# A change to a kernel

A Trainium2 kernel in Tile. Each change is traced through the code before it is run; then its result is given, and at the end why.

## The inputs

From the reference program:

~~~python
D_MODEL = 2048
BATCH = 1
SEQ = 256
DEPTH = 1
GRID_W = 64
CTX_LEN = 256
EPS = 1e-6
ATT_HEADS = 16
ATT_KV_HEADS = 4
ATT_GROUP = ATT_HEADS // ATT_KV_HEADS
ATT_HEAD_DIM = 128
ATT_WIDTH = ATT_HEADS * ATT_HEAD_DIM
ATT_KV_WIDTH = ATT_KV_HEADS * ATT_HEAD_DIM
WINDOW = 128
Q_BLOCK = 128
ROPE_BASE = 10000.0
HG_HEADS = 16
HG_EXPAND = 128
HG_HEAD_V = 128
HG_FDIM = HG_HEADS * HG_EXPAND
HG_VDIM = HG_HEADS * HG_HEAD_V
CHUNK = 64
LB_REST_INIT = 1.5
N_BRANCH = 2
OFF_ATT_Q = 0
OFF_ATT_K = OFF_ATT_Q + ATT_WIDTH
OFF_ATT_V = OFF_ATT_K + ATT_KV_WIDTH
OFF_ATT_G = OFF_ATT_V + ATT_KV_WIDTH
OFF_HG_Q = OFF_ATT_G + ATT_WIDTH
OFF_HG_FF = OFF_HG_Q + HG_FDIM
OFF_HG_FB = OFF_HG_FF + HG_FDIM
OFF_HG_I = OFF_HG_FB + HG_FDIM
OFF_HG_G = OFF_HG_I + HG_VDIM
OFF_MERGE = OFF_HG_G + HG_VDIM
IN_COLS = OFF_MERGE + N_BRANCH * D_MODEL
kernel_name = 'hybrid_hgrn2_swa_sink_block'
_drawn_inputs = setup_inputs
def setup_inputs(seed: int = 0) -> dict:
    key = jax.random.key(seed)
    ks = jax.random.split(key, 17)
    f32 = jnp.float32
    nrm = lambda k, shape: jax.random.normal(k, shape, dtype=f32)
    return {
        'x': nrm(ks[0], (BATCH, SEQ, D_MODEL)),
        'c': nrm(ks[1], (BATCH, D_MODEL)),
        'ctx': nrm(ks[2], (BATCH, CTX_LEN, D_MODEL)),
        'c_ctx': nrm(ks[3], (D_MODEL,)),
        'w_ada': nrm(ks[4], (DEPTH, D_MODEL, 3 * D_MODEL)) * (0.5 * D_MODEL ** -0.5),
        'b_ada': nrm(ks[5], (DEPTH, 3 * D_MODEL)) * 0.02,
        'norm_gain': 1.0 + 0.02 * nrm(ks[6], (DEPTH, D_MODEL)),
        'w_in': nrm(ks[7], (DEPTH, D_MODEL, IN_COLS)) * D_MODEL ** -0.5,
        'b_merge': nrm(ks[8], (DEPTH, N_BRANCH, D_MODEL)) * 0.02,
        'lb_logits_fwd': (0.1 * nrm(ks[9], (DEPTH + 1, HG_FDIM))).at[-1].add(LB_REST_INIT),
        'lb_logits_bwd': (0.1 * nrm(ks[10], (DEPTH + 1, HG_FDIM))).at[-1].add(LB_REST_INIT),
        'hgrn_norm_gain': 1.0 + 0.02 * nrm(ks[11], (DEPTH, HG_VDIM)),
        'w_o_hgrn': nrm(ks[12], (DEPTH, HG_VDIM, D_MODEL)) * HG_VDIM ** -0.5,
        'sink_logits': nrm(ks[13], (DEPTH, ATT_HEADS)) * 0.5,
        'w_o_attn': nrm(ks[14], (DEPTH, ATT_WIDTH, D_MODEL)) * ATT_WIDTH ** -0.5,
        'w_out': nrm(ks[15], (DEPTH, D_MODEL, D_MODEL)) * D_MODEL ** -0.5,
        'final_norm_gain': 1.0 + 0.02 * nrm(ks[16], (D_MODEL,)),
    }
def setup_inputs(seed=0):
    import zlib
    import numpy as np
    out = dict(_drawn_inputs(seed))
    spreads = {}
    factors = {'ctx': 6.502,
     'c_ctx': 3.121,
     'b_ada': 5.965,
     'norm_gain': 8.0,
     'b_merge': 21.596,
     'lb_logits_fwd': 2.936,
     'lb_logits_bwd': 2.984,
     'hgrn_norm_gain': 39.943,
     'sink_logits': 8.0,
     'final_norm_gain': 8.418}
    for name, (base, spread) in spreads.items():
        noise = np.random.default_rng([zlib.crc32(name.encode()), seed]).standard_normal(out[name].shape)
        drawn = base * np.exp(spread * noise) if base else spread * noise
        out[name] = jnp.asarray(drawn.astype(out[name].dtype))
    for name, factor in factors.items():
        out[name] = (out[name] * factor).astype(out[name].dtype)
    return out
~~~

## The kernel

This version passes the check below. Parts that the changes do not touch are left out, as marked.

~~~python
from contextlib import ExitStack
import concourse.bass as bass
import concourse.tile as tile
from concourse import mybir
from concourse._compat import with_exitstack
F32 = mybir.dt.float32
F32R = mybir.dt.float32r
U8 = mybir.dt.uint8
AF = mybir.ActivationFunctionType
ALU = mybir.AluOpType
PSUM = bass.MemoryType.PSUM
P = 128
D = 2048
T = 256
KT = D // P
HD = 128
# ... lines 17 to 19 left out
C_Q, C_K, C_V, C_G = 0, 2048, 2560, 3072
C_HQ, C_FF, C_FB, C_HI, C_HG = 5120, 7168, 9216, 11264, 13312
C_MA, C_MB = 15360, 17408
# ... lines 23 to 29 left out
def block_kernel(ctx: ExitStack, tc: tile.TileContext, x, c, cx, c_ctx, w_ada, b_ada, norm_gain, w_in,
# ... lines 31 to 33 left out
    def pl(name, bufs=1, **kw):
        return tc.tile_pool(name=name, bufs=bufs, **kw)
    few = ctx.enter_context(pl("few", side="right"))
    fp = ctx.enter_context(pl("fp", side="right"))
    pad = ctx.enter_context(pl("pad"))
    base = ctx.enter_context(pl("base"))
    wp = ctx.enter_context(pl("wp"))
    pj = ctx.enter_context(pl("pj", 4, space=PSUM))
    ps = ctx.enter_context(pl("ps", 1, space=PSUM))
    dram = ctx.enter_context(pl("dram", space=bass.MemoryType.DRAM))
    def row_bcast(src, n):
        return bass.AP(src.tensor, src.offset, [[0, P], [1, n]])
    def wload(w, row0, nk, col0, ncol, rp=None):
        raw = (rp or wp).tile([P, 1024], F32, tag="raw", name="raw", bufs=8 if rp else 4)
        rv = raw[:, : len(col0) * nk * ncol].rearrange("p (g k c) -> p g k c", g=len(col0), k=nk)
        for g, co in enumerate(col0):
            nc.sync.dma_start(rv[:, g], w[row0: row0 + nk * P, co: co + ncol].rearrange("(k p) c -> p k c", p=P))
        return raw, rv
    def wchunk(w, row0, nk, col0, ncol):
        cl = col0 if isinstance(col0, tuple) else (col0,)
        raw, rv = wload(w, row0, nk, cl, ncol)
        h = wp.tile([P, 1024], F32R, tag="wh", name="wh", bufs=3)
# ... lines 56 to 69 left out
    def proj_tok_g(w, col0, src, toks):
        banks = [bank() for _ in toks]
        for k0 in range(0, KT, 2):
            h, lo = wchunk(w, k0 * P, 2, col0, 512)
            for i, t in enumerate(toks):
                for j in range(2):
                    mm3(banks[i], src(k0 + j, t), (h[:, j, :], lo[:, j, :]), k0 + j == 0, k0 + j == KT - 1)
            yield len(toks) * 6 * 512
        return banks
    def result(g):
        while True:
            try:
                next(g)
            except StopIteration as e:
                return e.value
    def proj_tok(*a):
        return result(proj_tok_g(*a))
    def proj_col_chunk(banks, ch, k0, ntok, nk=4, j0=0):
        h, lo = ch
        for i in range(2):
            cs = slice(i * P, (i + 1) * P)
            for j in range(j0, j0 + nk):
                kt = k0 + j
                mm3(banks[i][:, :ntok], (h[:, j, cs], lo[:, j, cs]), (xH[:, kt, :ntok], xL[:, kt, :ntok]),
                    kt == 0, kt == KT - 1)
    def proj_col_g(w, col0):
        banks = [bank() for _ in range(2)]
        for k0 in range(0, KT, 4):
            proj_col_chunk(banks, wchunk(w, k0 * P, 4, col0, 256), k0, 512)
            yield 24 * 512
        return banks
    def proj_col_x_g(w, col0):
        banks = [bank() for _ in range(2)]
        for k0 in range(0, KT, 4):
            h, lo = wchunk(w, k0 * P, 4, col0, 256)
            for i in range(2):
                cs_ = slice(i * P, (i + 1) * P)
                for j in range(4):
                    kt = k0 + j
                    def both():
                        pe.matmul(banks[i].rearrange("p (a t) -> p a t", a=2), h[:, j, cs_], xHL[:, :, kt, :T],
                                  start=kt == 0, stop=kt == KT - 1)
                    if kt == 0:
                        both()
                    pe.matmul(banks[i][:, :T], lo[:, j, cs_], xH[:, kt, :T], start=False, stop=False)
                    if kt:
                        both()
            yield 24 * T
        return banks
    def halves_sum(bank_, tag, bufs):
        o = base.tile([P, 512], F32, tag=tag, name="hsum", bufs=bufs)
        act.activation(o[:, :T], bank_[:, T:], AF.Copy)
        dve.tensor_tensor(o[:, :T], bank_[:, :T], o[:, :T], op=ALU.add)
        return o[:, :T]
# ... lines 124 to 129 left out
    xHL = base.tile([P, 2, KT, 512], F32R, tag="xHL", name="xHL")
# ... lines 131 to 136 left out
        return f"al{turn[0] + 1}"
    def rstd_of(ss, n, rs):
        w = ss.shape[1]
        pool.tensor_scalar(rs, ss, 1.0 / n, EPS, op0=ALU.mult, op1=ALU.add)
        pool.tensor_tensor(rs, rs, mhalf[:, :w], op=ALU.pow)
# ... lines 142 to 149 stand in the diff
                dve.tensor_scalar(acc, wr[:, j, :], cc, None, op0=ALU.mult)
            else:
                dve.scalar_tensor_tensor(acc, wr[:, j, :], cc, acc, op0=ALU.mult, op1=ALU.add)
    def gate_end(acc, g):
        tq = ps.tile([P, 512], F32, tag="o" if g == 2 else "tp", name="tqg")
        for q in range(4):
            pe.transpose(tq[:, q * P: (q + 1) * P], acc[:, q * P: (q + 1) * P], ident)
# ... lines 157 to 160 left out
    def forget(banks, d, h0, F):
        for i in range(2):
            sg = base.tile([P, 512], F32, tag="sm", name="sg", bufs=3)
            act.activation(sg, banks[i], AF.Sigmoid)
            dve.tensor_scalar(F[:, i, :], sg, lbc[:, 2 + d, h0 + i: h0 + i + 1],
                              lbc[:, d, h0 + i: h0 + i + 1], op0=ALU.mult, op1=ALU.add)
    cg = pad.tile([P, KT], F32, name="cg")
    gcol = few.tile([P, KT], F32, name="gcol")
    gate_rows = dram.tile([KT, P], F32, name="gate_rows")
    F_dr = [[dram.tile([P, 1024], F32, name=f"F{d}_{n}") for n in range(8)] for d in range(2)]
    v_dr = [[dram.tile([P, 1024], F32, name=f"v{g}_{t}") for t in range(2)] for g in range(4)]
# ... lines 172 to 178 stand in the diff
        mod = st.tile([P, 2, KT, 2], F32, name="mod")
        rows = st.tile([48, P], F32, name="rows")
        rows2 = st.tile([80, P], F32, name="rows2")
        crow = st.tile([48, P], F32, name="crow")
        csig = st.tile([32, P], F32, name="csig")
        ssx = st.tile([P, 4], F32, name="ssx")
        ssy = st.tile([P, 4, 4], F32, name="ssy")
        rsx = st.tile([P, 4], F32, name="rsx")
        st.tile([P, 416], F32, name="space")
        X = st.tile([P, 4, D], F32, name="X")
        rv = lambda a: a.rearrange("(r p) -> r p", p=P)
        with tc.high_priority(3 * PRIO):
# ... lines 191 to 196 left out
            act.activation(csig, crow[:32], AF.Sigmoid)
            dve.tensor_tensor(crow[:32], csig, crow[:32], op=ALU.mult)
            tp = ps.tile([P, 512], F32, tag="tp", name="tp")
            pe.transpose(tp[:, :48], crow, ident[:48, :48])
            dve.tensor_copy(gcol, tp[:, 32:48])
            dve.tensor_copy(cg, tp[:, 0:16])
            pool.memset(cT, 0.0)
            dve.tensor_copy(cT[:, :, 0:2], tp[:, :32].rearrange("p (i k) -> p k i", i=2))
        nc.gpsimd.dma_start(rows[0:32, :], b_ada[0:4096].rearrange("(r p) -> r p", p=P))
        nc.gpsimd.dma_start(rows[32:48, :], rv(norm_gain))
        tp = ps.tile([P, 512], F32, tag="tp", name="tp")
        pe.transpose(tp[:, :48], rows, ident[:48, :48])
        dve.tensor_copy(cols[:, :48], tp[:, :48])
        dve.tensor_scalar(cols[:, 16:32], cols[:, 16:32], 1.0, None, op0=ALU.add)
        dgx = base.tile([P, 512], F32, tag="bb", name="dgx", bufs=2)
        ones = base.tile([P, 512], F32, tag="bb", name="onesx", bufs=2)[:, :P]
        pool.memset(ones, 1.0)
        rsb = fp.tile([P, 2, 512], F32, tag="acc", name="rsb")[:, 0, :]
        def turn_x(i):
            for n in range(4):
                junk = base.tile([P, 512], F32, tag="sm", name="junk", bufs=3)
# ... lines 218 to 220 left out
                else:
                    dve.scalar_tensor_tensor(junk, h, 1.0, h, op0=ALU.mult, op1=ALU.mult,
                                             accum_out=ssy[:, i, n: n + 1])
            with tc.high_priority(PRIO):
                dve.tensor_reduce(ssx[:, i: i + 1], ssy[:, i, :], mybir.AxisListType.X, ALU.add)
                rstd_of(ssx[:, i: i + 1], D, rsx[:, i: i + 1])
                dve.tensor_scalar(dgx[:, i * P: (i + 1) * P], ident, rsx[:, i: i + 1], None, op0=ALU.mult)
            for n in range(4):
# ... lines 229 to 232 left out
                if n % 2:
                    act.activation(blk, tk, AF.Copy)
                else:
                    dve.tensor_copy(blk, tk)
        def spread_rs():
            pr_ = ps.tile([P, 512], F32, tag="al2", name="prs")
            pe.matmul(pr_, ones, dgx, start=True, stop=True)
            with tc.high_priority(2 * PRIO):
                act.activation(rsb, pr_, AF.Copy)
        def modulation(k, n):
            w = n * P
            pa = ps.tile([P, 512], F32, tag="al1", name="pa")
            for k0 in range(0, KT, 4):
                rv_ = st.tile([P, 2, 4, 256], F32, tag="raw", name="raw", bufs=4)[:, :, :, :w]
                for s_ in range(2):
                    src = w_ada[k0 * P: (k0 + 4) * P, s_ * D + k * P: s_ * D + k * P + w]
# ... lines 249 to 253 left out
            part = base.tile([P, 512], F32, tag="bb", name="part", bufs=2)
# ... lines 255 to 260 left out
            tq = ps.tile([P, 512], F32, tag="tp", name="tq")
# ... lines 262 to 276 left out
            xm = base.tile([P, 512], F32, tag="sm", name="xm", bufs=3)
# ... lines 278 to 294 left out
            tb = ps.tile([P, 512], F32, tag="tp", name="tp")
# ... lines 296 to 310 left out
        def first_highs(u, n):
            tg, nb = FIRST[u % 3]
            f = [wp.tile([P, 1024], F32R, tag=tg_, name=tg_, bufs=3)[:, : n * 512] for tg_ in ("wh", "wl")]
# ... lines 314 to 350 left out
        def take(g, n):
            for _ in range(n):
                next(g, None)
        def rest(n):
            idle = ps.tile([P, 512], F32, tag="tp", name="idle")
# ... lines 356 to 365 left out
        with tc.manual_schedule(engines={mybir.EngineType.PE, mybir.EngineType.SP, mybir.EngineType.Activation,
                                         mybir.EngineType.DVE}):
            unit = modulation(*UNITS[0])
            for i in range(4):
                rest(8)
                take(unit, 1)
# ... lines 372 to 374 left out
            take(unit, 1)
            rest(4)
            take(unit, 9)
            rest(16)
            first = [(bank(), bank()), (bank(), bank()),
                     tuple(ps.tile([P, 512], F32, tag=tg, name="pf") for tg in ("o", "al2"))]
            plan = {0: 2, 2: 3, 3: 9}
            for u, (k, n) in enumerate(UNITS):
# ... lines 383 to 386 left out
                after = iter(())
# ... lines 388 to 391 left out
                for i, _ in enumerate(first_pieces(first, u, k, n)):
                    take(after, plan.get(i, 0))
                    if i == 3 and u + 1 < len(UNITS):
                        first_loads(u + 1, *UNITS[u + 1])
        with tc.manual_schedule(engines={mybir.EngineType.PE, mybir.EngineType.SP}):
            for b, (d, h0) in enumerate(((0, 0), (1, 0), (0, 2))):
                tg, nb = FIRST[b]
                ff = fp.tile([P, 2, 512], F32, tag=tg, name="ff", bufs=nb)
# ... lines 400 to 403 left out
        mkf = wp.tile([P, 1024], F32, tag="raw", name="mkf", bufs=4)[:, : 32 * len(LEVELS)]
# ... lines 405 to 410 left out
        return bank() if i < 4 else ps.tile([P, 512], F32, tag=("tp", "o", "al1", "al2")[i - 4], name="pm")
# ... lines 412 to 415 left out
    def run(g):
        for _ in g:
            pass
    def output_gate(g):
        bg = yield from proj_tok_g(w_in, C_HG + 512 * g, x_st, range(2))
        for t in range(2):
            sg = base.tile([P, 512], F32, tag="sm", name="sgg", bufs=3)
            act.activation(sg, bg[t], AF.Sigmoid)
            dve.tensor_tensor(sg, bg[t], sg, op=ALU.mult)
            nc.gpsimd.dma_start(hg_dr[g][:, t * 512: (t + 1) * 512], sg)
    def gates():
        for g in range(4):
            for k0 in range(0, KT, 2):
                gate_chunk(accT[:, 0, :], g, k0)
                yield
            gate_end(accT[:, 0, :], g)
        yield
        tg = ps.tile([P, 512], F32, tag="tp", name="tgr")
        pe.transpose(tg[:KT, :P], gcol, ident)
# ... lines 435 to 440 stand in the diff
            return sp.tile([P, 1024], F32, tag="T", name="T", bufs=2)
        def token_sums(g):
            def a(h, kh):
                return [X[:, 8 * kh + 4 * g: 8 * kh + 4 * g + 4, :].rearrange("p k (a h t) -> p k a h t", a=2, h=2)
                        [:, :, :, h, :].bitcast(F32) for X in (xH, xL)]
            def v(t):
                return t.rearrange("p (k a t) -> p k a t", k=4, a=2)
            def put(i, t):
                ks = slice(4 * g, 4 * g + 4)
                dst = [S[:, z, i, ks, :].rearrange("p k t -> p (k t)") for z in range(2)]
                act.activation(dst[0], t, AF.Copy)
                dve.tensor_tensor(dst[1], t, dst[0].bitcast(F32), op=ALU.subtract)
            def step(out, x_, y_, op):
# ... lines 454 to 456 left out
            step(v(p), a21[0], a22[0], ALU.add)
            step(v(q), a21[1], a22[1], ALU.add)
            step(p, p, q, ALU.add)
            put(0, p)
            step(v(q), v(p), a11[0], ALU.subtract)
            step(v(q), v(q), a11[1], ALU.subtract)
            put(1, q)
            for i, b in ((3, a12), (2, a22)):
                step(v(p), b[0], v(q), ALU.subtract)
                step(v(p), v(p), b[1], ALU.add)
# ... lines 467 to 489 left out
        def two(src):
            h = wp.tile([P, 1024], F32R, tag="wh", name="wh", bufs=3)
            lo = wp.tile([P, 1024], F32R, tag="wl", name="wl", bufs=3)
            with tc.high_priority(PRIO):
                act.activation(h, src, AF.Copy)
                dve.tensor_tensor(lo, src, h.bitcast(F32), op=ALU.subtract)
            return h, lo
        def quad_col(d, h0):
            co = (C_FF, C_FB)[d] + h0 * HD
            b = {n: wload(w_in, 1024 * (n[0] == "2"), 8, (co + HD * (n[1] == "2"),), HD)[0]
                 for n in ("11", "12", "22", "21")}
            m_ = [bank8() for _ in range(3)]
            into = {0: (0, True), 1: (1, True), 2: (0, False), 3: (1, False), 4: (0, False), 5: (2, True), 6: (0, False)}
            sg = [base.tile([P, 512], F32, tag="sm", name="sg", bufs=3) for _ in range(2)]
            s15 = fp.tile([P, 2, 512], F32, tag="F1", name="s15")
# ... lines 505 to 508 left out
            for (i, _, mv), src in zip(ORDER, combos(b)):
# ... lines 510 to 517 left out
                with tc.high_priority(2 * PRIO):
                    if i < 2:
                        act.activation(s15[:, i, :], m_[i], AF.Copy)
                    elif i == 2:
                        su = base.tile([P, 512], F32, tag="bb", name="su", bufs=2)
                        act.activation(su, m_[0], AF.Copy)
                    elif i == 3:
                        joined(m_[1], su, half(sg[1], 0))
                    elif i == 4:
                        joined(m_[0], s15[:, 1, :], half(sg[1], 1))
                    elif i == 5:
                        joined(m_[2], s15[:, 0, :], half(sg[0], 0))
                    else:
                        act.activation(half(sg[0], 1), pairs_of(m_[0][:, T:]), AF.Copy)
                        dve.tensor_tensor(half(sg[0], 1), pairs_of(m_[0][:, :T]), half(sg[0], 1), op=ALU.add)
            F = fp.tile([P, 2, 512], F32, tag="F0", name="F0", bufs=2)
            for i in (1, 0):
                act.activation(sg[i], sg[i], AF.Sigmoid)
# ... lines 536 to 541 stand in the diff
            sn = {}
            def add(o, x_, y_):
                dve.tensor_tensor(o, x_, y_, op=ALU.add)
            def done_with(i):
                def place(t, c):
                    return out[t][:, :, c * T: (c + 1) * T]
                with tc.high_priority(2 * PRIO):
                    if i < 2:
                        sn[i] = base.tile([P, 512], F32, tag="sm", name="sn", bufs=3)
                        act.activation(sn[i], m_[i], AF.Copy)
                    elif i == 2:
                        sn[2] = base.tile([P, 512], F32, tag="bb", name="sn", bufs=2)
                        add(sn[2], m_[2], sn[0])
                    elif i == 3:
                        sn[3] = base.tile([P, 512], F32, tag="bb", name="sn", bufs=2)
# ... lines 557 to 565 left out
            for s in range(2):
                b = {n: wload(w_in, 1024 * (n[0] == "2") + 512 * s, 4, (col0 + T * (n[1] == "2"),), T)[0]
                     for n in ("11", "12", "22", "21")}
                for (i, _, st_), src in zip(ORDER, combos(b)):
# ... lines 570 to 572 left out
                    for k in range(4):
                        sh, sl = [st_(4 * s + k)[:, z] for z in range(2)]
                        for z in range(2):
                            o = m_[i][:, z * T: (z + 1) * T]
                            pe.matmul(o, sh[:, z, :], h[:, k, :], start=s == 0 and k == 0 and z == 0, stop=False,
                                      skip_group_check=True)
                            pe.matmul(o, sh[:, z, :], lo[:, k, :], start=False, stop=False, skip_group_check=True)
                            pe.matmul(o, sl[:, z, :], h[:, k, :], start=False, stop=s == 1 and k == 3 and z == 1,
# ... lines 581 to 586 stand in the diff
            bv0 = proj_tok(w_in, C_HI, x_st, range(4))
            for g in range(2):
                token_sums(g)
            for t in range(2):
                vo = fp.tile([P, 2, 512], F32, tag="F0", name="vo", bufs=2)
                with tc.high_priority(2 * PRIO):
                    act.activation(vo[:, 0, :], bv0[t], AF.Copy)
# ... lines 594 to 605 stand in the diff
        if late is not None:
            pool.tensor_copy(bb[:, 0:1], late)
        nc.gpsimd.dma_start(bb, row_bcast(b_merge[row: row + 1, n * 512: (n + 1) * 512], 512))
        return bb
    hp = ctx.enter_context(pl("hg", reuse_waits="tile"))
    bH = hp.tile([P, KT, T], F32R, name="bH")
    bL = hp.tile([P, KT, T], F32R, name="bL")
# ... lines 613 to 615 left out
    def ctx_decay(F):
        rev = lambda a: bass.AP(a.tensor, a.offset + T - 2, [list(a.ap[0]), [-1, T - 1]])
        for d in range(2):
            e = base.tile([P, 512], F32, tag="sm", name="e", bufs=3).rearrange("p (h t) -> p h t", h=2)
            for i in range(2):
                if d == 0:
                    pool.memset(e[:, i, T - 1: T], 1.0)
                    dve.tensor_tensor_scan(rev(e[:, i, 0: T - 1]), rev(F[0][:, i, T + 1: 512]), zeros[:, : T - 1], 1.0,
                                           ALU.mult, ALU.add)
                else:
                    pool.memset(e[:, i, 0:1], 1.0)
                    dve.tensor_tensor_scan(e[:, i, 1:T], F[1][:, i, T: 511], zeros[:, : T - 1], 1.0, ALU.mult, ALU.add)
            dve.scalar_tensor_tensor(F[d][:, :, T:], F[d][:, :, T:], -1.0, e, op0=ALU.add, op1=ALU.mult)
    def pair(g, p, grp, F, banks_q):
        h0 = 4 * g + 2 * p
        v, vc, _ = grp
# ... lines 632 to 641 left out
        for i in range(2):
            qs = halves_sum(banks_q[i], "sm", 3)
            qi = qT[:, i * T: (i + 1) * T]
            act.activation(qi, qs, AF.Sigmoid)
            dve.tensor_tensor(qi, qi, qs, op=ALU.mult)
        dve.tensor_tensor(v3(A[:, 2, :]), v3(qT), F[0][:, :, 0:T], op=ALU.mult)
        dve.tensor_tensor(v3(A[:, 1, :]), v3(qT), F[1][:, :, 0:T], op=ALU.mult)
# ... lines 649 to 655 left out
        kslot = {1: Kmt[:, 0], 2: Kmt[:, 1], 4: fc[0], 8: Kmt[:, 0], 16: qk[:, 0], 32: F[0][:, :, :T], 64: accT[:, 1]}
        qslot = {1: fc[1], 2: accT[:, 1], 8: Kmt[:, 1], 16: qk[:, 1], 32: fc[0]}
        def copies(b):
            for slots, a in ((kslot, 0), (qslot, 1)):
                if b in slots:
                    dst, src = slots[b], mix(a, 3 - 2 * a, 0, 512, b)
                    if len(dst.shape) == 3:
                        for h in range(2):
                            act.activation(dst[:, h].rearrange("p (n two b) -> p n two b", two=2, b=b),
                                           mix(a, 3 - 2 * a, h * T, T, b), AF.Copy)
                    else:
                        act.activation(dst.rearrange("p (n two b) -> p n two b", two=2, b=b), src, AF.Copy)
        def cut(slot, t0, n):
            return slot[:, t0 // T, t0 % T: t0 % T + n] if len(slot.shape) == 3 else slot[:, t0: t0 + n]
        def level(al, c0, b):
# ... lines 671 to 685 left out
        def keep(al, c0, b):
            if b == 64:
                for c in range(2):
                    hf = slice(64 * c, 64 * c + 64)
# ... lines 690 to 698 left out
        def spread():
            for g in range(4):
                rows = slice(32 * g, 32 * g + 32)
                for z in range(2):
                    c0 = 32 * (g ^ z)
# ... lines 704 to 772 left out
        for al, c0, b in ((a3, 0, 8), (a3, P, 16), (a3, 2 * P, 32), (a4, 0, 64)):
# ... lines 774 to 779 left out
        KT = Kmt[:, 0, :]
        act.activation(KT, kt, AF.Copy)
        for al, c0, b in ((a3, 0, 8), (a3, P, 16), (a3, 2 * P, 32), (a4, 0, 64)):
# ... lines 783 to 787 left out
        for d in range(2):
            for i in range(2):
                c0 = (2 * d + i) * HD
                pe.matmul(own[:, c0: c0 + HD], KT[:, c0: c0 + HD], v[:, d, (2 * p + i) * HD: (2 * p + i + 1) * HD],
                          start=True, stop=True)
        for d in range(2):
            for i in range(2):
                c0 = (2 * d + i) * HD
# ... lines 796 to 815 left out
        for t in range(2):
            for i in range(2):
                dve.scalar_tensor_tensor(ot[:, t, i, :], ob[:, t, i, :], rs[:, 2 * t + i: 2 * t + i + 1],
                                         grp[2][:, t, (2 * p + i) * HD: (2 * p + i + 1) * HD],
                                         op0=ALU.mult, op1=ALU.mult)
        def turned():
            to = ps.tile([P, 2, 2, HD], F32, tag="tp", name="to")
# ... lines 823 to 825 left out
            for i in range(2):
# ... lines 827 to 829 left out
                act.activation(bH[:, h, :], tv, AF.Copy, scale=gc)
                dve.scalar_tensor_tensor(bL[:, h, :], tv, gc, bH[:, h, :].bitcast(F32), op0=ALU.mult, op1=ALU.subtract)
        done[:] = [turned]
    done = []
    STEP = 24 * 512
    def weave(g, filler):
        ahead = 0
        for want in g:
            ahead -= want * STEP
            while ahead < 0:
                got = next(filler, None)
# ... lines 841 to 843 left out
        run(filler)
    def alternate(g, filler, n):
        for _ in g:
            for _ in range(n):
                next(filler, None)
        run(filler)
    def load_values(g, grp):
        grp[:2] = [hp.tile([P, 2, 512], F32, tag=tg, name=tg) for tg in ("v", "vc")]
        for t in range(2):
            dv = v_dr[g][t].rearrange("p (a c) -> p a c", a=2)
            for z in (1, 0):
                nc.gpsimd.dma_start(grp[z][:, t, :], dv[:, z, :])
    def load_gate(g, grp):
        grp[2] = hp.tile([P, 2, 512], F32, tag="gate", name="gate")
        nc.gpsimd.dma_start(grp[2].rearrange("p t c -> p (t c)"), hg_dr[g])
    def merge_out(row, n):
        bm = yield from proj_tok_g(w_in, (C_MA, C_MB)[row] + n * 512, x_st, range(2))
        bb = bias_row(row, n)
        for t in range(2):
            sg = base.tile([P, 512], F32, tag="sm", name="sgm", bufs=3)
            dve.tensor_tensor(sg, bm[t], bb, op=ALU.add)
            act.activation(sg, sg, AF.Sigmoid)
            nc.gpsimd.dma_start((ma_dr, mb_dr)[row][n][:, t * 512: (t + 1) * 512], sg)
    def rope(dst, src, t):
        cos = cs[:, K_COS + t * HD: K_COS + (t + 1) * HD].unsqueeze(1).to_broadcast([P, 4, HD])
        dve.tensor_tensor(dst, src.rearrange("p (h d) -> p h d", h=4), cos, op=ALU.mult)
        tmp = base.tile([P, 4, 2, 2, 32], F32, tag="bb", name="rt", bufs=2)
        sv = src.rearrange("p (h a s d) -> p h a s d", h=4, a=2, s=2)
        sn = cs[:, K_SIN + t * HD: K_SIN + (t + 1) * HD].rearrange("p (a s d) -> p a s d", a=2, s=2)
        for s in range(2):
            dve.tensor_tensor(tmp[:, :, :, s, :], sv[:, :, :, 1 - s, :],
                              sn[:, :, s, :].unsqueeze(1).to_broadcast([P, 4, 2, 32]), op=ALU.mult)
        tf = tmp.rearrange("p h a s d -> p h (a s d)")
        dve.tensor_tensor(dst, dst, tf, op=ALU.add)
    XH, XL = xH[:, :, T:], xL[:, :, T:]
# ... lines 879 to 898 stand in the diff
            nc.gpsimd.dma_start(F[d].rearrange("p i t -> p (i t)"), F_dr[d][n])
# ... lines 900 to 913 stand in the diff
            got = next(side, None)
            if got is None:
                break
            units += got
            if F is None and n < 7 and units >= 4 * STEP:
                F = load_forgets(n + 1)
            yield got
        if n < 7:
            F = F or load_forgets(n + 1)
            res[:] = [F, (yield from proj_col_x_g(w_in, C_HQ + 2 * (n + 1) * HD))]
        else:
            run(side)
# ... lines 926 to 933 stand in the diff
    def merge_gate(bm, n, row, dst):
        bb = biases.pop((row, n), None)
        if bb is None:
            bb = bias_row(row, n)
        for t in range(2):
# ... lines 939 to 946 stand in the diff
        for n in range(8):
            if n % 2 == 0:
                load_values(n // 2, grps[n // 2])
                load_gate(n // 2, grps[n // 2])
# ... lines 951 to 956 stand in the diff
        sl = slice(t * P, (t + 1) * P)
        return bH[:, kt, sl], bL[:, kt, sl]
    def part_a(n):
        by = proj_tok_g(w_oh, n * 512, b_st, range(2))
        for z in range(4):
            take(gate, 1)
            for _ in range(2):
                next(by)
        by = result(by)
        for t in range(2):
            dve.tensor_tensor(y[n][:, t, :], by[t], y[n][:, t, :], op=ALU.mult)
    for n in range(4):
        y[n] = hp.tile([P, 2, 512], F32, tag="vc", name="y") if n == 3 else \
            fp.tile([P, 2, 512], F32, tag="F0" if n < 2 else "F1", name="y", bufs=2 if n < 2 else 1)
# ... lines 971 to 973 left out
    run(gate)
    def k_mov(j):
        return XH[:, 2 * j: 2 * j + 2, :], XL[:, 2 * j: 2 * j + 2, :]
    def v_st(kt, j):
        r, co = 8 + 2 * kt + j // 2, (j % 2) * HD
        return XH[:, r, co: co + HD], XL[:, r, co: co + HD]
    sgb = {}
    Q_TAGS = (("v", "qk"), ("gate", "so"))
    G_TAGS = ((hp, "Km"), (fp, "acc"))
    def gt_tile(j, shape, name):
        po, tg = G_TAGS[j % 2]
        return po.tile(shape, F32, tag=tg, name=name)
    at = hp
    with tc.manual_schedule(engines={mybir.EngineType.PE}):
        sk = few.tile([P, 16], F32, name="sk")
# ... lines 989 to 995 stand in the diff
                for t in range(2):
                    for j in range(4):
                        pe.transpose(tks[t][:, j * P: (j + 1) * P], kr[:, 2 * z + t, j, :], ident)
                for t in range(2):
# ... lines 1000 to 1008 stand in the diff
                tk = ps.tile([P, 512], F32, tag="o", name="tkq")
                for i in range(4):
                    pe.transpose(tk[:, i * P: (i + 1) * P], qr[:, i, :], ident)
                qh, ql = [X[:, t].rearrange("p h t -> p (h t)") for X in st["q"]]
# ... lines 1013 to 1036 stand in the diff
                j, t, i = n // 8, n // 4 % 2, n % 4
                h = 4 * j + i
                sc = ps.tile([P, 512], F32, tag=alt(), name="sc")
                mm3(sc.rearrange("p (a k) -> p a k", a=2), [X[:, t, i, :] for X in sts[j]["q"]], k_mov(j), True, True)
                mt = sc[:, (1 - t) * P: (2 - t) * P]
                tri = cs[:, K_TRI + t * P: K_TRI + (t + 1) * P]
# ... lines 1043 to 1045 left out
                dve.tensor_scalar(mx[:, 1:2], mx[:, 0:1], sk[:, h: h + 1], -1.0, op0=ALU.max, op1=ALU.mult)
                pr = base.tile([P, 512], F32, tag="sm", name="pr", bufs=3)
# ... lines 1048 to 1051 left out
                act.activation(pr, pr, AF.Copy, scale=mx[:, 2:3])
                prs[n] = pr
            def turned(n):
                i = n % 4
                if i == 0:
                    pTs[n // 4] = [at.tile([P, 4, 4, P], F32R, tag=tg, name="pT") for tg in ("A", "X2")]
                pT = pTs[n // 4]
                tk = ps.tile([P, 4, P], F32, tag="tp", name="tkp")
                for q in range(4):
                    pe.transpose(tk[:, q, :], prs[n][:, q * P: (q + 1) * P], ident)
                split(pT[0][:, :, i, :], pT[1][:, :, i, :], tk)
            def values(m):
# ... lines 1064 to 1068 left out
                br = base.tile([P, 4, P], F32, tag="bb", name="br", bufs=2)
                dve.tensor_tensor(br, ob.rearrange("p (h t) -> p h t", h=4), sts[j]["g"][:, :, t * P: (t + 1) * P],
                                  op=ALU.mult)
                hs = slice(4 * j, 4 * j + 4)
                split(bH[:, hs, t * P: (t + 1) * P], bL[:, hs, t * P: (t + 1) * P], br)
            for n in range(35):
                if n < 32:
                    with tc.high_priority(2 * PRIO):
                        scores(n)
                yield
                with tc.high_priority(2 * PRIO):
                    if n % 4 == 2 and n > 2:
                        values(n // 4 - 1)
# ... lines 1082 to 1100 stand in the diff
    for t in range(2):
        nc.sync.dma_start(xv[t], x[t * P: (t + 1) * P, :])
        nc.sync.dma_start(fg[t], row_bcast(fin_gain[t * 1024: (t + 1) * 1024], 1024))
        nc.gpsimd.dma_start(gt[t], row_bcast(gate_rows[8 * t: 8 * t + 8, :], 1024))
    def part_b(n):
        by = proj_tok(w_oa, n * 512, b_st, range(2))
        for t in range(2):
            yt = base.tile([P, 512], F32, tag="sm", name="yt", bufs=3)
            dve.tensor_tensor(yt, by[t], sgb[n][:, t, :], op=ALU.mult)
            dve.tensor_tensor(y[n][:, t, :], y[n][:, t, :], yt, op=ALU.add)
        tks = [ps.tile([P, 4, P], F32, tag=tg, name="tky") for tg in ("tp", "o")]
# ... lines 1112 to 1114 left out
                    pe.transpose(tks[t][:, i, :], y[n][:, t, i * P: (i + 1) * P], ident)
        for t in range(2):
            ks = slice(4 * n, 4 * n + 4)
            split(XH[:, ks, t * P: (t + 1) * P], XL[:, ks, t * P: (t + 1) * P], tks[t])
    for n in range(4):
# ... lines 1120 to 1129 stand in the diff
        return XH[:, kt, sl], XL[:, kt, sl]
    fin = few.tile([P, 16], F32, name="fin")
    ssf = fin[:, :10].rearrange("p (t n) -> p t n", t=2)
    rsf = fin[:, 10:12]
    def settle(t, bo, c0, width, slot):
        cl = slice(c0, c0 + width)
        ch = slice(c0 % 1024, c0 % 1024 + width)
        ht = base.tile([P, 512], F32, tag="bb", name="ht", bufs=2)[:, :width]
        dve.tensor_tensor(ht, bo, gt[c0 // 1024][:, ch], op=ALU.mult)
        dve.tensor_tensor(xv[t][:, cl], xv[t][:, cl], ht, op=ALU.add)
        sq = base.tile([P, 512], F32, tag="sm", name="fsq", bufs=3)[:, :width]
        act.activation(sq, xv[t][:, cl], AF.Square, accum_out=ssf[:, t, slot: slot + 1])
        dve.tensor_tensor(xv[t][:, cl], xv[t][:, cl], fg[c0 // 1024][:, ch], op=ALU.mult)
    lw = [fp.tile([P, 4, 256], F32, tag=tg, name="lw", bufs=nb) for tg, nb in FIRST] + \
# ... lines 1144 to 1147 left out
    def last_weights(i):
        ks = slice(4 * i, 4 * i + 4)
        dve.tensor_tensor(lw[i], lw[i], gt[1][:, 768:].unsqueeze(1).to_broadcast([P, 4, 256]), op=ALU.mult)
        split(bH[:, ks, :], bL[:, ks, :], lw[i])
    for n in range(3):
        bo = [bank() for _ in range(2)]
        for k0 in range(0, KT, 2):
            h, lo = wchunk(w_out, k0 * P, 2, n * 512, 512)
            for t in range(2):
                for j in range(2):
                    mm3(bo[t], y_st(k0 + j, t), (h[:, j, :], lo[:, j, :]), k0 + j == 0, k0 + j == KT - 1)
# ... lines 1159 to 1163 left out
    bo = [bank() for _ in range(2)]
    for k0 in range(0, KT, 4):
        h, lo = wchunk(w_out, k0 * P, 4, D - 512, 256)
        for t in range(2):
            for j in range(4):
                mm3(bo[t][:, :256], y_st(k0 + j, t), (h[:, j, :], lo[:, j, :]), k0 + j == 0, k0 + j == KT - 1)
    for t in range(2):
# ... lines 1171 to 1173 left out
        dve.tensor_scalar(tot, tot, 1.0 / D, EPS, op0=ALU.mult, op1=ALU.add)
    for t in range(2):
        be = bank()
        with tc.manual_schedule(engines={mybir.EngineType.PE}):
            for kt in range(KT):
                mm3(be[:, :256], y_st(kt, t), (bH[:, kt, :], bL[:, kt, :]), kt == 0, kt == KT - 1)
        with tc.high_priority(PRIO):
# ... lines 1181 to 1183 left out
            sq = base.tile([P, 512], F32, tag="sm", name="fsq", bufs=3)[:, :256]
            dve.tensor_tensor_reduce(sq, xe, xe, 1.0 / D, fin[:, 12 + t: 13 + t], op0=ALU.mult, op1=ALU.add,
                                     accum_out=rs)
            pool.tensor_tensor(rs, rs, mhalf[:, :1], op=ALU.pow)
        for c0, c1, on_act in ((0, 512, True), (512, 1024, False), (1024, 1536, True), (1536, D, False)):
            o_ = xv[t][:, c0: c1]
            if on_act:
                act.activation(o_, o_, AF.Copy, scale=rs)
            else:
                e = min(c1, D - 256)
                dve.tensor_scalar(xv[t][:, c0: e], xv[t][:, c0: e], rs, None, op0=ALU.mult)
                if e < c1:
                    dve.scalar_tensor_tensor(xv[t][:, e: c1], xv[t][:, e: c1], rs, fg[1][:, e - 1024: c1 - 1024],
                                             op0=ALU.mult, op1=ALU.mult)
            (nc.scalar if on_act else nc.sync).dma_start(out[t * P: (t + 1) * P, c0: c1], o_)
# ... lines 1199 to 1243 left out
~~~

## The check

Each version is built for the chip and then run in the instruction-level simulator with its race detector on. The run must end, and the outputs must be finite and agree with the reference within bounds. A version can fail by a data race, a semaphore race, a deadlock, NaN or inf, wrong values, a read of memory that it has not written, or a refusal by the build. The simulator fills memory that was never written with NaN and refuses most reads of bytes that still belong to an earlier tile. Tile gives a tile its slot at its first write; tiles of one tag take their slots in the order in which the code first writes them, while other ready work may be reordered; a deadlock over slots is found when the kernel is built. The race detector takes semaphore waits and drains, with what follows from them, as order. Queue order serves between TensorE's matmuls and transposes, except in the row-tile case below; on another engine it does not order a compute instruction's write after an earlier compute instruction's read, whatever the distance. It also counts as data races, when nothing orders them, two engines on one PSUM bank and 32-partition quadrant, reads included; two matmuls from different row tiles of one tiling mode into one bank and quadrant; and two Pool instructions in which different Q7 cores both read or both write the same 16 partitions, the cores being counted from each operand's start partition. A wait on an engine's compute instruction covers its earlier compute instructions. Most reads of SBUF or PSUM bytes last written under another tensor's name are refused, padding included.

## Change 1, to the kernel above

~~~diff
--- before.py
+++ after.py
@@ -142,8 +142,14 @@
     def x_st(kt, t):
         sl = slice(t * P, (t + 1) * P)
         return xH[:, kt, sl], xL[:, kt, sl]
+    wg_at = []
     def gate_chunk(acc, g, k0):
-        wr = wload(w_ada, k0 * P, 2, (4096 + 512 * g,), 512)[1][:, 0]
+        if wg_at:
+            wr = fp.tile([P, 2, 512], F32, tag=wg_at[0], name="wg", bufs=wg_at[1])
+            nc.sync.dma_start(wr, w_ada[k0 * P: (k0 + 2) * P, 4096 + 512 * g: 4608 + 512 * g]
+                              .rearrange("(k p) c -> p k c", p=P))
+        else:
+            wr = wload(w_ada, k0 * P, 2, (4096 + 512 * g,), 512)[1][:, 0]
         for j in range(2):
             cc = cg[:, k0 + j: k0 + j + 1]
             if k0 + j == 0:
@@ -172,7 +178,8 @@
     hg_dr = [dram.tile([P, 1024], F32, name=f"hg{g}") for g in range(4)]
     ma_dr = [dram.tile([P, 1024], F32, name=f"ma{n}") for n in range(4)]
     mb_dr = [dram.tile([P, 1024], F32, name=f"mb{n}") for n in range(4)]
-    k_dr = dram.tile([P, 2048], F32, name="k_dr")
+    kv_dr = [[dram.tile([P, 1024], F32, name=f"kv{i}_{t}") for t in range(2)] for i in range(2)]
+    cg_dr = [dram.tile([P, 1024], F32, name=f"cg{j}") for j in range(3)]
     FIRST = (("F0", 2), ("F1", 1), ("F0", 2))
     with pl("st", reuse_waits="tile") as st:
         cT = st.tile([P, KT, 32], F32, name="cT")
@@ -435,6 +442,8 @@
         grow_ = base.tile([P, 512], F32, tag="sm", name="grow", bufs=3)
         act.activation(grow_[:KT, :P], tg[:KT, :P], AF.Copy)
         nc.gpsimd.dma_start(gate_rows, grow_[:KT, :P])
+    accT = fp.tile([P, 2, 512], F32, tag="acc", name="acc")
+    gate = gates()
     with pl("sp", reuse_waits="tile") as sp:
         S = sp.tile([P, 2, 4, 8, T], F32R, name="S")
         def tmp():
@@ -536,6 +545,8 @@
                 act.activation(F[:, i, :], sg[i], AF.Identity, scale=lbc[:, 2 + d, h0 + i: h0 + i + 1],
                                bias=lbc[:, d, h0 + i: h0 + i + 1])
             nc.gpsimd.dma_start(F_dr[d][h0 // 2], F.rearrange("p i t -> p (i t)"))
+            wg_at[:] = ["F0", 2]
+            take(gate, 1)
         def quad_tok(col0, dst):
             m_ = [None] * 7
             out = [fp.tile([P, 2, 512], F32, tag="F0", name="vo", bufs=2) for _ in range(2)]
@@ -581,6 +592,8 @@
                                       skip_group_check=True)
                     if s == 1:
                         done_with(i)
+            wg_at[:] = ["F1", 1]
+            take(gate, 2)
             for t in range(2):
                 nc.gpsimd.dma_start(dst[t], out[t].rearrange("p a c -> p (a c)"))
         with tc.manual_schedule(engines={mybir.EngineType.PE}):
@@ -594,12 +607,14 @@
                     dve.tensor_copy(vo[:, 1, :], bv0[2 + t])
                 nc.gpsimd.dma_start(v_dr[0][t], vo.rearrange("p a c -> p (a c)"))
             run(output_gate(0))
+            for g in range(1, 4):
+                quad_tok(C_HI + 512 * g, v_dr[g])
+            for i, co in enumerate((C_K, C_V)):
+                quad_tok(co, kv_dr[i])
             for n in range(1, 8):
                 for d in range(2):
                     if (d, n) != (0, 1):
                         quad_col(d, 2 * n)
-            for g in range(1, 4):
-                quad_tok(C_HI + 512 * g, v_dr[g])
     biases = {}
     def bias_row(row, n, late=None):
         bb = base.tile([P, 512], F32, tag="bb", name="bb", bufs=2)
@@ -879,20 +894,22 @@
     def split(dh, dl, src, **kw):
         act.activation(dh, src, AF.Copy, **kw)
         dve.tensor_tensor(dl, src, dh.bitcast(F32), op=ALU.subtract)
-    def attn_keys():
-        bk = yield from proj_tok_g(w_in, C_K, x_st, range(4))
+    def attn_values():
         for t in range(4):
-            kr_ = base.tile([P, 512], F32, tag="sm", name="kr", bufs=3)
-            if t < 2:
-                rope(kr_.rearrange("p (h d) -> p h d", h=4), bk[t], t)
-            else:
-                act.activation(kr_, bk[t], AF.Copy)
-            nc.gpsimd.dma_start(k_dr[:, t * 512: (t + 1) * 512], kr_)
-    def attn_values():
-        bv = yield from proj_tok_g(w_in, C_V, x_st, range(4))
-        for t in range(4):
+            vr = base.tile([P, 512], F32, tag="sm", name="vr", bufs=3)
+            nc.gpsimd.dma_start(vr, kv_dr[1][t % 2][:, (t // 2) * 512: (t // 2 + 1) * 512])
             rows = slice(8 + 2 * t, 10 + 2 * t)
-            split(XH[:, rows, :], XL[:, rows, :], bv[t].rearrange("p (r c) -> p r c", r=2))
+            split(XH[:, rows, :], XL[:, rows, :], vr.rearrange("p (r c) -> p r c", r=2))
+    def attn_gates(j):
+        for hf in range(2):
+            bg = yield from proj_col_x_g(w_in, C_G + 512 * j + 256 * hf)
+            for i, b in enumerate(bg):
+                gs = halves_sum(b, "bb", 2)
+                sg = base.tile([P, 512], F32, tag="sm", name="sga", bufs=3)[:, :T]
+                act.activation(sg, gs, AF.Sigmoid)
+                dve.tensor_tensor(sg, sg, gs, op=ALU.mult)
+                c0 = (2 * hf + i) * T
+                nc.gpsimd.dma_start(cg_dr[j][:, c0: c0 + T], sg)
     def load_forgets(n):
         F = [fp.tile([P, 2, 512], F32, tag=f"F{d}", name=f"F{d}", bufs=2 - d) for d in range(2)]
         for d in (1, 0):
@@ -900,14 +917,12 @@
         ctx_decay(F)
         return F
     def side_work():
-        for step in ((output_gate(1), merge_out(0, 0), output_gate(2)), (attn_keys(),),
-                     (merge_out(0, 1), output_gate(3), merge_out(0, 2)),
-                     (merge_out(0, 3), merge_out(1, 2), merge_out(1, 3)), (attn_values(),)):
-            for g in step:
-                yield from g
-                yield 0
+        for g in (output_gate(1), merge_out(0, 0), output_gate(2), merge_out(0, 1), merge_out(0, 2), output_gate(3),
+                  merge_out(0, 3), merge_out(1, 1), merge_out(1, 2), merge_out(1, 3), attn_gates(1), attn_gates(2)):
+            yield from g
+            yield 0
     side = side_work()
-    SIDE = (13, 14, 9, 13, 14, 13, 14, 9)
+    SIDE = (13, 13, 13, 13, 13, 13, 13, 17)
     def inputs(n, res):
         units, F = 0, None
         for _ in range(SIDE[n]):
@@ -926,8 +941,8 @@
     def with_gates(filler):
         for got in filler:
             count[0] += got
-            if count[0] >= 3 * STEP:
-                count[0] -= 3 * STEP
+            if count[0] >= 4 * STEP:
+                count[0] -= 4 * STEP
                 next(gate, None)
             yield got
     y = [None] * 4
@@ -939,8 +954,8 @@
             dve.tensor_tensor(dst[:, t, :], bm[t], bb, op=ALU.add)
             act.activation(dst[:, t, :], dst[:, t, :], AF.Sigmoid)
     with tc.manual_schedule(engines={mybir.EngineType.PE}):
-        accT = fp.tile([P, 2, 512], F32, tag="acc", name="acc")
-        gate, count = gates(), [0]
+        wg_at[:] = []
+        count = [0]
         grps = [[None] * 3 for _ in range(4)]
         res = [load_forgets(0), None]
         res[1] = result(proj_col_x_g(w_in, C_HQ))
@@ -951,6 +966,8 @@
             nxt = [None] * 2
             weave(pair(n // 2, n % 2, grps[n // 2], *res), with_gates(inputs(n, nxt)))
             res = nxt
+            if n == 0:
+                attn_values()
         for f in done:
             f()
     def b_st(kt, t):
@@ -989,7 +1006,13 @@
         pool.tensor_copy(sk[:, 0:1], gcol[:, 0:1])
         nc.gpsimd.dma_start(sk, row_bcast(sink, 16))
         kr = at.tile([P, 4, 4, HD], F32, tag="A", name="kr")
-        nc.gpsimd.dma_start(kr.rearrange("p t h d -> p (t h d)"), k_dr)
+        kx = at.tile([P, 2, 512], F32, tag="gate", name="kx")
+        for t in range(2):
+            kd = kv_dr[0][t].rearrange("p (a c) -> p a c", a=2)
+            nc.gpsimd.dma_start(kx[:, t, :], kd[:, 0, :])
+            nc.gpsimd.dma_start(kr[:, 2 + t].rearrange("p h d -> p (h d)"), kd[:, 1, :])
+        for t in range(2):
+            rope(kr[:, t], kx[:, t, :], t)
         def keys():
             for z in range(2):
                 tks = [ps.tile([P, 512], F32, tag=tg, name="tkk") for tg in ("tp", "o")]
@@ -1000,9 +1023,10 @@
                     dst = [X[:, z: 8: 2, t * P: (t + 1) * P] for X in (XH, XL)]
                     split(dst[0], dst[1], tks[t].rearrange("p (j t) -> p j t", j=4))
                 yield
-        def group_in(j, st):
-            bq = yield from proj_tok_g(w_in, C_Q + 512 * j, x_st, range(2))
+        def turner(j, st, bq):
             def turn_q(t):
+                if t == 0:
+                    st["q"] = [at.tile([P, 2, 4, P], F32R, tag=tg, name="qTa") for tg in Q_TAGS[j % 2]]
                 qr = base.tile([P, 4, HD], F32, tag="bb", name="qr", bufs=2)
                 rope(qr, bq[t], t)
                 yield
@@ -1013,24 +1037,38 @@
                 with tc.high_priority(2 * PRIO):
                     act.activation(qh, tk, AF.Copy, scale=HD ** -0.5)
                     dve.scalar_tensor_tensor(ql, tk, HD ** -0.5, qh.bitcast(F32), op0=ALU.mult, op1=ALU.subtract)
-            turning = [turn_q(t) for t in range(2)]
-            next(turning[0])
-            st["q"] = [at.tile([P, 2, 4, P], F32R, tag=tg, name="qTa") for tg in Q_TAGS[j % 2]]
+            for t in range(2):
+                yield from turn_q(t)
+                yield
+        def gates_in(j, st, turning):
             st["g"] = gt_tile(j, [P, 4, T], "ga")
             for hf in range(2):
                 bg = proj_col_x_g(w_in, C_G + 512 * j + 256 * hf)
-                for k0 in range(0, KT, 4):
+                for _ in range(4):
                     next(bg)
                     yield
-                    if (hf, k0) == (0, 0):
-                        next(turning[1])
-                    if hf == 0 and k0 in (4, 12):
-                        next(turning[k0 // 8], None)
+                    next(turning, None)
                 for i, b in enumerate(result(bg)):
                     gs = halves_sum(b, "bb", 2)
                     gi = st["g"][:, 2 * hf + i, :]
                     act.activation(gi, gs, AF.Sigmoid)
                     dve.tensor_tensor(gi, gi, gs, op=ALU.mult)
+        def gates_at(j, st):
+            st["g"] = gt_tile(j, [P, 4, T], "ga")
+            nc.gpsimd.dma_start(st["g"].rearrange("p h t -> p (h t)"), cg_dr[j])
+        def queries(j, st, turning, then=None):
+            g = proj_tok_g(w_in, C_Q + 512 * j, x_st, range(2))
+            for k in range(8):
+                next(g)
+                yield
+                next(turning, None)
+                if k == 3 and then:
+                    then()
+            return turner(j, st, result(g))
+        def group_in(j, st):
+            turning = yield from queries(j, st, iter(()))
+            next(turning)
+            yield from gates_in(j, st, turning)
         def attend(sts):
             prs, pTs = {}, {}
             def scores(n):
@@ -1082,19 +1120,23 @@
                     if 2 <= n < 34:
                         turned(n - 2)
                 yield
-        def gates_b(n):
-            sgb[n] = yield from proj_tok_g(w_in, C_MB + n * 512, x_st, range(2))
         def fill(sts):
-            for j in range(1, 4):
-                yield from group_in(j, sts[j])
-            yield from gates_b(0)
-            sg0 = gt_tile(0, [P, 2, 512], "sgb")
-            merge_gate(sgb[0], 0, 1, sg0)
-            sgb[0] = sg0
-            yield from gates_b(1)
+            gates_at(1, sts[1])
+            turning = yield from queries(1, sts[1], iter(()))
+            turning = yield from queries(2, sts[2], turning)
+            turning = yield from queries(3, sts[3], turning, lambda: gates_at(2, sts[2]))
+            yield from gates_in(3, sts[3], turning)
+            sgb[0] = yield from proj_tok_g(w_in, C_MB, x_st, range(2))
         sts = [{} for _ in range(4)]
         alternate(keys(), group_in(0, sts[0]), 4)
-        alternate(attend(sts), fill(sts), 1)
+        filler = fill(sts)
+        for i, _ in enumerate(attend(sts)):
+            if i < 13 or i % 2:
+                next(filler, None)
+        run(filler)
+        sg0 = gt_tile(0, [P, 2, 512], "sgb")
+        merge_gate(sgb[0], 0, 1, sg0)
+        sgb[0] = sg0
     xv = [at.tile([P, D], F32, tag=tg, name="xv") for tg in ("A", "X2")]
     fg = [at.tile([P, 1024], F32, tag=tg, name="fg") for tg in Q_TAGS[0]]
     gt = [at.tile([P, 1024], F32, tag=tg, name="gt") for tg in Q_TAGS[1]]
@@ -1120,10 +1162,7 @@
         part_b(n)
         if n < 3:
             sgn = gt_tile(n + 1, [P, 2, 512], "sgb")
-            if n == 0:
-                merge_gate(sgb[1], 1, 1, sgn)
-            else:
-                nc.gpsimd.dma_start(sgn.rearrange("p t c -> p (t c)"), mb_dr[n + 1])
+            nc.gpsimd.dma_start(sgn.rearrange("p t c -> p (t c)"), mb_dr[n + 1])
             sgb[n + 1] = sgn
     def y_st(kt, t):
         sl = slice(t * P, (t + 1) * P)
~~~

### Trace

**Step 1, the hunks in order.**
1. `gate_chunk` may load into an fp tile of tag `wg_at[0]` instead of `raw`.
2. `k_dr` becomes `kv_dr` (2×2) plus `cg_dr` (3), all DRAM.
3. `accT` (fp, "acc") and `gate` are created before pool `sp`.
4. `quad_col` ends with `wg_at = ["F0", 2]` and one gate step.
5. `quad_tok` takes two gate steps with `["F1", 1]` before its store.
6. The `quad_tok` calls move ahead of the `quad_col` calls, with two more for C_K and C_V.
7. `attn_keys` goes, `attn_values` becomes a plain reload, and `attn_gates` is new.
8. The side list and `SIDE` are rewritten.
9. `with_gates` steps every 4 STEP instead of 3.
10. `accT` is no longer made here, `wg_at` is emptied, and `attn_values()` runs after n == 0.
11. `kr` is loaded from `kv_dr` through `kx` (hp, "gate") with rope.
12. `turner`, `gates_in`, `gates_at` and `queries` replace the old `group_in` body.
13. `fill` and its driving loop are rewritten; `sgb[1]` now comes from `mb_dr`.

**Step 2, gate chunk operands.** `wr` is [P,2,512], and the source is 256 rows by 512 columns, arranged as p, k, c. The last column is 4608 + 1536 = 6144, the width of `w_ada`. `wr[:, j, :]` is DVE input from SBUF, as before. F0 and F1 tiles already have 4 KiB per partition, so no slot grows.

**Step 3, can F0 or F1 stall on wg?** In `quad_tok`, both F0 slots hold `out`; wg uses F1, and its second tile waits only for DVE reads of the first. Those reads need `accT` and `cg` alone. In `quad_col`, F takes F0, then wg takes F0; the next F needs the earlier F's store or the earlier wg's reads to end. Neither depends on later work. `wg_at[:] = []` precedes `load_forgets(0)`, so pairs return to `raw`.

**Step 4, gate_end inside sp.** Five `quad_tok` calls give 10 gate steps and 13 `quad_col` calls give 13, 23 in all. `gate_end(0)` falls on step 9 (fifth `quad_tok`), `gate_end(1)` on step 17 (seventh `quad_col`). Both come after all seven products of that quad are written and read in code, so no open accumulation holds "tp". The transposes wait for a reader already written down.

**Step 5, layout of kv_dr.** For v, `vo[:, 0]` is token block t and `vo[:, 1]` is block 2+t, stored to `v_dr[0][t]`; `quad_tok` fills the same layout for the other groups. `attn_values` reads `kv_dr[1][t % 2]`, half `t // 2`: block 3 is tile 1, half 1, correct. For keys, `kd[:, 0, :]` goes to `kx` and is roped into `kr[:, t]`; `kd[:, 1, :]` goes to `kr[:, 2+t]`, unroped. That matches the removed code. All four blocks of `kr` are written before `keys()`.

**Step 6, is the context half of xH still needed when attn_values overwrites rows 8 to 15?** Its context readers were `token_sums`, the quads and the two removed projections, besides those in pool `st`. All remaining ones stand in the sp phase or before it; later projections read `xHL[..., :T]`, `xH[:, kt, :T]` or `x_st` with range(2). Nothing printed reads it later.

**Step 7, side counts.** Three `output_gate`, seven `merge_out` and two `attn_gates`, each 8 yields plus `yield 0`, make 108. `SIDE` sums to 7·13 + 17 = 108. `output_gate(2)` ends at entry 27, inside n = 2, before the load at n = 4. `output_gate(3)` ends at entry 54, inside n = 4, before n = 6. `mb_dr[1..3]` are all written. `attn_gates` writes all 1024 columns of `cg_dr[j]`.

**Step 8, gate steps inside pairs.** Step 25 brings `gate_end(2)`, tag "o", at 8 STEP. Pair 0 supplies 12·0.5 + 2 = 8 STEP, so this is the final yield of its filler. Previously 66 STEP / 3 gave 22 steps in pairs, so tag "o" was met only in `part_a`. Step 33 (`gate_end(3)`, "tp") is at 40 STEP. The pairs accumulate 8, 16, 23.5, 31.5, 39, so it lies 1 STEP into pair 5; the old "tp" cases, at 27 and 51 STEP, lay 1 STEP into pairs 3 and 6. Step 34 (`tgr`, "tp") is 5 STEP into pair 5, a new place. Would a pair hold "o" or "tp" across such a yield with PE writes to come? PE order is manual, so that would deadlock. The tags and yields of `pair` here are left out; this stays open.

**Step 9, turner against scores.** Filler steps come on i < 13 and on odd i. `scores(8)` follows 15 steps, `scores(16)` 23, `scores(24)` 31. `queries(1)` occupies steps 1–8; its turner runs on 10, 11, 12, 13, so q[1] is complete. q[2] is turned on 18–21 and q[3] on 26–29. All are in time. `gates_at(1)` is step 1 and `gates_at(2)` step 21; `values(4)` follows 25. g[3] is finished at 33; `values(6)` follows 37.

**Step 10, slots in attention.** g[2] reuses "Km" at i = 29; `values(1)`, the last reader of g[0], is at n = 10, i about 20. Recount: step 21 is 13 + 8, the eighth odd i from 13, which is i = 27 (yield 27, n = 13). Still later than n = 10. g[3] reuses "acc" from i = 43, n = 21, after `values(3)` at n = 18. q[2] reuses "v"/"qk" at n = 11 after `scores(7)`; q[3] reuses "gate"/"so" at n = 19 after `scores(15)`. `kx` leaves "gate" after two ropes.

**Step 11, banks and small tags.** pj has four banks: one `bq` pair and one projection in progress. `turner` drains `bq` within four steps, before a third pair is wanted. "sm" is full with three `pr` tiles in attention, and the filler takes none of it; `halves_sum` uses "bb". `qr` and a finished `tmp` share "bb" with `br`; `values(2)` at n = 14 does fall between rope and transposes of q[2], yet `tmp` has been freed by DVE alone, so `br` has a slot.

**Step 12, weighing.** Layouts, counts and slots close by printed lines. The riskiest new access is the gate PSUM tile placed in pairs ("o" at 8 STEP, "tp" at 44), where hidden yields decide; that would show as a deadlock at build. The other risk, `attn_values` overwriting xH, closes because the remaining projections read only `:T`. The forecast is a pass, with deadlock as the alternative.

Verdict before the run: it passes the check (chance of passing: 76 in 100).

### Result

The version passed the check. It also gave the right result on a Trainium2 chip.

## Why change 1 passed

A near version deadlocked:

~~~text
DeadlockException: Deadlock detected!
Tile wg_3950 (needed by I-3951, InstDMACopy from kernel.py::149) is waiting for a slot of tag 'F1' of pool 'fp' (bufs=1); all of that tag's slots are held by wg_3724.
Tile raw_3958 (needed by I-3959, InstDMACopy from kernel.py::50) is waiting for a slot of tag 'raw' (without tag= or offset=, a tile's tag is its name) of pool 'wp' (bufs=4); all of that tag's slots are held by raw_3730, raw_3732, raw_3734, raw_3956.
Tile tqg_3716 (needed by I-3717, InstMatmult from kernel.py::162) is waiting for a slot of tag 'tp' of pool 'ps' (bufs=1); all of that tag's slots are held by pm_3513.
[cut]
~~~

From that version to this one:

~~~diff
--- before.py
+++ after.py
@@ -593,6 +593,6 @@
                     if s == 1:
                         done_with(i)
-                wg_at[:] = ["F1", 1]
-                take(gate, 1)
+            wg_at[:] = ["F1", 1]
+            take(gate, 2)
             for t in range(2):
                 nc.gpsimd.dma_start(dst[t], out[t].rearrange("p a c -> p (a c)"))
~~~

The change lets `take(gate, …)` run inside the quads, and its ninth step is `gate_end(0)`, which needs the one "tp" slot. `quad_tok` takes that slot too: `return bank() if i < 4 else ps.tile(…("tp", "o", "al1", "al2")[i - 4]…)` gives "tp" when `i` is 4; the lines that set `i` and that call it in `quad_tok` are left out. The sums of every product there stay open from `s == 0` to `s == 1`.

In the passing version `take(gate, 2)` stands after the `s` loop. By then `done_with(i)` has written the reads of all seven products, so "tp" can be freed before the transposes need it.

The near version took one step in each `s` trip. Steps 1 to 8 use four `quad_tok` calls, so step 9 falls in the fifth call, after `s == 0`. The message shows `tqg_3716` waiting for "tp", held by `pm_3513`, which has the name that line gives to the products' tiles. Its closing matmuls are written later, and `manual_schedule` keeps PE in written order, so neither can go on. The waits of `wg_3950` on "F1" and `raw_3958` on "raw" likely follow from this.

The rule, a slot is freed only after its tile's last use while PE keeps code order, comes from the code and the message.

The trace in hindsight. The forecast was right. Step 4 decided it: `gate_end(0)` on step 9, in the fifth `quad_tok`, after all seven products are read.

Step 3, "Those reads need `accT` and `cg` alone": after step 9 the first product of the next group overwrites `acc`, so it also waits for the transposes of `gate_end(0)`; the wait of `wg_3950` on "F1" in the near version fits this.

Step 6, "Its context readers were `token_sums`, the quads and the two removed projections": the list leaves out `bv0 = proj_tok(w_in, C_HI, x_st, range(4))`, which also stands in the sp phase.

Step 9, "`values(4)` follows 25": it stands at n = 22 after yield 44, so 13 + 16 = 29 filler steps precede it.

Step 10, "reuses "Km" at i = 29": it is i = 27, as its own recount says.

Step 11, "`values(2)` at n = 14 does fall between rope and transposes of q[2]": q[2] is turned at i = 21, 23, 25 and 27, and `values(2)` comes after yield 28.

None changes the outcome. Step 8 left "o" and "tp" inside `pair` open, on left-out lines; the build's success settles that they do not deadlock.

To carry over. When filler work that takes a PSUM tile is put into a loop under a manual PE order, find each trip in which it asks for that tag and check that no accumulation still open across trips holds the tag's only slot there.
